# A change to a kernel

A Trainium2 kernel in raw Bass. Each change is traced through the code before it is run; then its result is given, and at the end why.

## The inputs

From the reference program:

~~~python
D_MODEL = 1024
BATCH = 1
SEQ = 256
DEPTH = 2
CHUNK = 64
Q_BLOCK = 128
N_MIXERS = 3
N_HEADS = 16
HEAD_DIM = D_MODEL // N_HEADS
INNER = N_HEADS * HEAD_DIM
IDX_HEADS = 8
IDX_DIM = 64
TOPK_MAX = 256
DIFF_HEADS = N_HEADS // 2
DIFF_DIM = HEAD_DIM
ROPE_THETA = 10000.0
LN_EPS = 1e-5
RMS_EPS = 1e-5
ALPHA = (2.0 * DEPTH) ** 0.25
BETA = (8.0 * DEPTH) ** -0.25
A_IN = 4 * INNER + IDX_HEADS * IDX_DIM + IDX_HEADS + IDX_DIM
B_IN = 4 * INNER
C_IN = 4 * INNER
N_MEM = 256
GRID_W = 64
EPS = 1e-6
FOURIER_GROUPS = 4
FOURIER_GROUP_DIM = D_MODEL // 8
FOURIER_WIDTH = FOURIER_GROUPS * FOURIER_GROUP_DIM
NA_HEADS = 4
NA_HEAD_DIM = D_MODEL // 8
NA_WIDTH = NA_HEADS * NA_HEAD_DIM
NA_KH = 8
NA_KW = 16
AB_IN_WIDTH = FOURIER_WIDTH + 3 * NA_WIDTH
AB_OUT_WIDTH = FOURIER_WIDTH + NA_WIDTH
CONV_WIDTH = 3
XA_HEADS = 4
XA_HEAD_DIM = D_MODEL // XA_HEADS
D_FF = 2 * D_MODEL
N_EVEN = (DEPTH + 1) // 2
N_ODD = DEPTH // 2
_drawn_inputs = setup_inputs
def setup_inputs(seed=0):
    out = dict(first_inputs(seed))
    for name, value in second_inputs(seed + 1).items():
        if name != "x":
            out[name + "_2"] = value
    return out
def setup_inputs(seed=0):
    import zlib
    import numpy as np
    out = dict(_drawn_inputs(seed))
    spreads = {}
    factors = {'rpb_2': 8.0, 'xa_norm_g_2': 3.354, 'ffn_conv_b_2': 3.534}
    for name, (base, spread) in spreads.items():
        noise = np.random.default_rng([zlib.crc32(name.encode()), seed]).standard_normal(out[name].shape)
        drawn = base * np.exp(spread * noise) if base else spread * noise
        out[name] = __import__('jax').numpy.asarray(drawn.astype(out[name].dtype))
    for name, factor in factors.items():
        out[name] = (out[name] * factor).astype(out[name].dtype)
    return out
~~~

## The kernel

This version passes the check below. Parts that the changes do not touch are left out, as marked.

~~~python
import math
from contextlib import ExitStack
import numpy as np
import concourse.bass as bass
from concourse import mybir
F32 = mybir.dt.float32
F32R = mybir.dt.float32r
ALU = mybir.AluOpType
ACT = mybir.ActivationFunctionType
P = 128
D = 1024
S = 256
KT = D // P
CW = 256
# ... lines 15 to 26 left out
XA_SCALE = float(CW) ** -0.5
# ... lines 28 to 45 left out
def schedule():
    phases, at, count = {}, 0, {"act": 0, "dve": 0}
    order = []
    def add(name, chunks, reader, outs=None, deep=1, wide=False, apart=False):
# ... lines 50 to 53 left out
        p.base = count[reader]
        p.end = p.base + p.outs
# ... lines 56 to 58 left out
        p.before = order[-2] if len(order) >= 2 else None
        p.pair = 0 if p.prev is None else p.prev.pair if p.prev.apart else 2 - p.prev.pair
# ... lines 61 to 82 left out
    add("vn", 2, "act", wide=True)
    add("fourier", 0, "dve", 4)
# ... lines 85 to 104 left out
PH, NCHUNK = schedule()
# ... lines 106 to 118 left out
TOKBASE = bases(("qi", 1), ("qa", 2), ("ka", 2), ("va", 2), ("vb0", 1), ("vb1", 1), ("zf", 1), ("vn", 1), ("vx0", 2), ("vx1", 2), ("fd1", 2))
XBASE = bases(*[(u, 4) for u in ("first", "B", "mix0", "xa0", "ffn0", "mix1", "xa1", "ffn1")])
GBASE = bases(("A", 8), ("B", 8), ("ffn0", 8), ("conv", 4), ("ffn1", 8))
YBASE = bases(("A", 8), ("B", 8), ("F", 4), ("N", 4), ("X0", 4), ("ffn0", 8), ("conv", 4), ("X1", 4), ("ffn1", 8))
UBASE = bases(("A", 16), ("N", 4), ("X0", 4), ("X1", 4))
OBASE = bases(("A", 16), ("B", 16), ("F", 4), ("N", 4), ("X0", 4), ("X1", 4))
# ... lines 125 to 131 left out
def build(nc, w, xt, memt, vecs, cst, wkw, dft, rpb, gain, out):
    ctx = ExitStack()
    with ctx:
# ... lines 135 to 145 left out
        yh, yl = [yy[:, q, :, :] for q in range(2)]
# ... lines 147 to 170 left out
        banks = ctx.enter_context(nc.psum_tensor("banks", [P, 8, 512], F32))
        bank = [banks[:, i, :] for i in range(8)]
# ... lines 173 to 183 left out
        def b3(i):
            return bank[i][:, :].rearrange("p (a b) -> p a b", a=2)
# ... lines 186 to 198 left out
        EVEN, ODD = slice(0, P + 1), slice(P + 1, S)
# ... lines 200 to 207 left out
        gain_row = gflat[:, 0:D]
        m_raw = v[:, :, :].rearrange("p a b -> p (a b)").rearrange("p (k s) -> p k s", k=KT)
        FULL = (slice(0, S), slice(S, 2 * S))
        NEAR = (slice(0, P), slice(P, P + S))
        score, selneg = wk(8), wk(9)
        def rows(name):
            return NEAR if name == "A" else FULL
        def depth(name):
            return (3, 4, 5) if name == "A" else (2, 2, 3)
        def probs(name, a):
            return wk((2, 3, 6, 7, 8)[a % 5] if name == "A" else (2, 3, 6)[a % 3])
        EARLY = 5
        OA_FROM, OA_TILES = 9, 4
        FIRST_HALF, B_EARLY, B_LOOP = 5, 11, 15
        IN_PARTS = 13
        third = [qz[:, 12 + 2 * i:14 + 2 * i, :].rearrange("p a b -> p (a b)") for i in range(2)]
        fourth = [qz[:, 8 + 2 * i:10 + 2 * i, :].rearrange("p a b -> p (a b)") for i in range(2)]
        def turned(name, a):
            if name == "A":
                return (wk(4), wk(5), fourth[0], fourth[1])[a % 4]
            return wk(4 + a % 2)
        def turned_kept(name):
            return 4 if name == "A" else 2
        def z_kept(a):
            return (wk(2), wk(3), wk(6), wk(7), third[0])[a % 5]
        def z_args(a):
            return (wk(8), wk(9), third[1], fourth[0])[a % 4]
        def logit_bank(name, a):
            if name == "A":
                if a in (2, 3):
                    return bank[PH["attA"].pair + a % 2]
                if a >= 6:
# ... lines 240 to 245 stand in the diff
        cpad = [work[:, 516 * i:516 * i + 516].rearrange("p (a b) -> p a b", a=2) for i in range(2)]
        raw_full = [sem(f"raw_full{i}") for i in range(RAW_SLOTS)]
        first_half = sem("first_half")
        x_in = [sem(f"x_in{i}") for i in range(2)]
        const_in, kiw_in = sem("const_in"), sem("kiw_in")
        mem_in, m_saved, m_back = sem("mem_in"), sem("m_saved"), sem("m_back")
        k_saved, k_back = sem("k_saved"), sem("k_back")
        rpb_in, dft_in, stored = sem("rpb_in"), sem("dft_in"), sem("stored")
        hi_ready, lo_ready = sem("hi_ready"), sem("lo_ready")
        w_used, tok_full = sem("w_used"), sem("tok_full")
        act_evac, dve_evac = sem("act_evac"), sem("dve_evac")
        evac = {"act": act_evac, "dve": dve_evac}
        filled = sem("filled")
        kiw_full, wi_ready = sem("kiw_full"), sem("wi_ready")
        rope_done, rope_turned, rope_kept = sem("rope_done"), sem("rope_turned"), sem("rope_kept")
        is_full, rel_ready, is_added = sem("is_full"), sem("rel_ready"), sem("is_added")
        x_hi, x_lo = sem("x_hi"), sem("x_lo")
        sq_ready, acc_done, mean_full = sem("sq_ready"), sem("acc_done"), sem("mean_full")
        st_full, st_read, st_pow, st_diag = sem("st_full"), sem("st_read"), sem("st_pow"), sem("st_diag")
        bc_full, rb_ready = sem("bc_full"), sem("rb_ready")
        s_full, s_read, e_done, p_ready = sem("s_full"), sem("s_read"), sem("e_done"), sem("p_ready")
        t_full, t_evac, o_full = sem("t_full"), sem("t_evac"), sem("o_full")
        y_hi, g_lo, gated_b = sem("y_hi"), sem("g_lo"), sem("gated_b")
        low_out = sem("low_out")
        z_hi, z_split, tri_ready = sem("z_hi"), sem("z_split"), sem("tri_ready")
        z_full, z_abs, z_ln, z_sp = sem("z_full"), sem("z_abs"), sem("z_ln"), sem("z_sp")
        z_neg, c_full, z_arg, z_prob = sem("z_neg"), sem("c_full"), sem("z_arg"), sem("z_prob")
        f_full, f_copied, f_mixed, f_joined = sem("f_full"), sem("f_copied"), sem("f_mixed"), sem("f_joined")
        ln_c, ln_g, ln_h = sem("ln_c"), sem("ln_g"), sem("ln_h")
        gate_in, centre_ready, cv_ready = sem("gate_in"), sem("centre_ready"), sem("cv_ready")
        ge_ready, pf_ready = sem("ge_ready"), sem("pf_ready")
        m_hi, m_lo = sem("m_hi"), sem("m_lo")
# ... lines 278 to 293 left out
        def _(sp):
# ... lines 295 to 318 left out
            for t in range(2):
                for b, done in enumerate((fin_act, fin_dve)):
                    sp.wait_ge(done, t + 1)
                    cols = slice(2 * CW * b, 2 * CW * b + 2 * CW)
# ... lines 323 to 327 left out
        def _(pe):
            def enter(p):
                if p.prev is not None and p.prev.apart:
                    pe.wait_ge(evac[p.prev.reader], p.prev.end - 1)
                elif p.before is not None:
                    pe.wait_ge(evac[p.before.reader], p.before.end)
            def first_tiles(name, operand, ready, tiles, halves=(0, 1)):
                p = PH[name]
                oh, ol = [operand[:, q, :, :] for q in range(2)]
                slot, b = p.n0 % 2, b3(p.pair)
                for k in tiles:
# ... lines 339 to 350 left out
            def project(name, operand, ready=None, hooks={}, tile0=0, done=0):
# ... lines 352 to 356 left out
                def round_(i, first, hooks=hooks, ready=ready, last=False):
                    for c in range(per):
# ... lines 359 to 362 left out
                        b = b3(p.pair + o)
                        if p.apart:
                            b = banks[:, p.pair ^ 2 * o:, :]
                            if first and o and eighths == 0:
                                pe.wait_ge(evac[p.prev.reader], p.prev.end)
                        k0 = eighths * KT
                        early = ready if o == 0 else None
                        if eighths == 0 and not first:
                            pe.wait_ge(evac[p.reader], 2 * i + (p.base + o - 1))
                        def product(k, q, j):
                            kk, part = tile0 + k0 + k, slice(j * P, j * P + P)
# ... lines 374 to 376 left out
                            if p.apart:
                                at = slice(S, 2 * S) if q == 2 and apart else slice(0, S)
# ... lines 379 to 390 left out
                        def steps(j, tiles):
                            if early:
                                for k in tiles:
# ... lines 394 to 397 left out
                            for k in tiles:
# ... lines 399 to 409 left out
                        if early:
                            for tiles in ((range(done, KT),) if done else (range(KT - 2), range(KT - 2, KT))):
                                for j in range(2):
                                    if tiles[0] == 0:
                                        split_wait(j)
                                    steps(j, tiles)
# ... lines 416 to 427 left out
                elif hooks or p.base < 2:
# ... lines 429 to 442 left out
            def project_tokens(name, oh, ol, ready=None, hooks={}, tile0=0, order=(0, 1, 2)):
                p = PH[name]
                enter(p)
                for c in range(p.n):
                    n = p.n0 + c
                    slot = n % 2
                    for half in range(2):
# ... lines 450 to 456 left out
                        def product(t, e, q, last):
                            k = 4 * (c % 2) + 2 * half + e
                            mm = pe.matmul(bank[p.pair + t][:, :], (oh, oh, ol)[q][:, tile0 + k, t * P:t * P + P],
                                           (wh, wl, wh)[q][:, slot, half, e * 2 * CW:(e + 1) * 2 * CW],
# ... lines 461 to 466 left out
                        def free(t):
                            if c >= 2 and c % 2 == 0 and half == 0:
                                pe.wait_ge(evac[p.reader], p.base + c - 1 + t)
# ... lines 470 to 486 left out
            def turn_stream(t):
                if t:
                    pe.wait_ge(h_kept, t)
                else:
                    pe.wait_ge(t_evac, UBASE["X1"] + 4)
                    pe.wait_ge(dve_evac, PH["ox1"].end)
# ... lines 493 to 496 left out
            def project_last(ready):
                p = PH["fd1"]
                enter(p)
                for c in range(p.n):
                    n, block, at = p.n0 + c, c // 4, c % 4
                    slot = n % 2
                    if c == 4:
                        pe.wait_ge(evac[p.prev.reader], p.prev.end)
                    for half in range(2):
                        pe.wait_ge(lo_ready, 2 * n + half + 1)
                        for t in range(2):
                            for e in range(2):
# ... lines 509 to 512 left out
                                for q in range(3):
                                    mm = pe.matmul(bank[(p.pair ^ 2 * block) + t][:, :],
                                                   (yh, yh, yl)[q][:, k, t * P:t * P + P],
                                                   (wh, wl, wh)[q][:, slot, half, e * 2 * CW:(e + 1) * 2 * CW],
# ... lines 517 to 536 left out
            def y_ready(key, low, base, tiles):
                return lambda k: ((y_hi, YBASE[key] + k // tiles + 1), (low, base + k // tiles + 1))
            def mixer_ready(k):
                return ((y_hi, YBASE["F"] + k + 1),
                        (dve_evac, (PH["fourier"].base + k if k < 4 else PH["attN"].base + k - 4) + 1))
            def scores(name, a):
# ... lines 543 to 545 left out
                if name[0] == "X":
                    pe.wait_ge(dve_evac, PH["qx" + name[1]].base + a + 1)
                for t in range(2):
                    part = slice(t * P, t * P + P)
                    if name == "N":
# ... lines 551 to 556 left out
            def score_pair(*heads):
                u = UBASE["A"] + heads[-1]
                if heads[0] == 8:
                    pe.wait_ge(act_evac, PH["va"].end)
                if heads[0] == 4:
                    pe.wait_ge(s_read, 2 * (u - 3))
                elif heads[0] >= 6:
                    pe.wait_ge(s_read, 2 * (u - (1 if heads[0] == 6 else 2)))
                for t in range(2):
                    for a in heads:
                        r = slice(HD * (a % 2), HD * (a % 2) + HD)
                        mm = pe.matmul(logit_bank("A", a)[:, NEAR[t]], qz[r, a // 2, t * P:t * P + P],
                                       kt[r, a // 2, 0:S if t else P], start=True, stop=True)
                        if t == 1:
                            mm.then_inc(s_full, 1)
            def turn_probs(name, a):
                u = UBASE[name] + a
                pe.wait_ge(p_ready, 2 * u + 2)
                if a >= 2:
                    pe.wait_ge(t_evac, u - 1)
                pr = probs(name, a)
                near = name == "A"
                for s in range(2):
                    for t in range(s if near else 0, 2):
                        at = 2 * P * s + P * (t - s if near else t)
                        key = rows(name)[t].start + P * s
                        mm = pe.transpose(bank[6 + a % 2][:, at:at + P], pr[:, key:key + P], ident)
                mm.then_inc(t_full, 1)
            def soft_attention(name, heads, value_ops, group, p, values_in):
                u0 = UBASE[name]
                def turn(a):
                    turn_probs(name, a)
                def values(a):
# ... lines 590 to 598 stand in the diff
                def value_pair(a):
                    pe.wait_ge(t_evac, u0 + a + 2)
                    g = a // 2
                    if g >= 2:
                        pe.wait_ge(dve_evac, p.base + g - 1)
                    b = bank[p.pair + g % 2]
                    for late in range(2):
                        for head in (a, a + 1):
                            r, cols, pr = slice(HD * (head % 2), HD * (head % 2) + HD), slice(HD * head, HD * head + HD), turned(name, head)
                            if late:
                                pe.matmul(b[r, P:S], v[:, 1, cols], pr[:, S:S + P], start=False, stop=True).then_inc(o_full, 1)
                            else:
                                pe.matmul(b[r, 0:S], v[:, 0, cols], pr[:, 0:S], start=True, stop=False)
                turns, _, sums = depth(name)
                if name == "A":
                    for t in range(EARLY, heads + sums):
                        if t >= OA_FROM and t % 2 and (t - OA_FROM) // 2 < OA_TILES:
                            if t == OA_FROM:
                                pe.wait_ge(act_evac, PH["va"].end)
                            first_tiles("oa", yy, y_ready("A", g_lo, GBASE["A"], 1), [(t - OA_FROM) // 2])
                        if t < heads + turns:
                            turn(t - turns)
                        if t == EARLY + 1:
                            pe.wait_ge(act_evac, PH[values_in].end)
                            pe.wait_ge(s_read, 2 * (u0 + 3) + 2)
                            enter(p)
                        if t % 2 and t + 1 < heads:
                            score_pair(t + 1, t + 2)
                        if t % 2 == 0:
                            value_pair(t - sums - 1)
                    return
                for t in range(2, heads + sums):
# ... lines 631 to 634 left out
                    if t == sums:
                        enter(p)
                        pe.wait_ge(act_evac, PH[values_in].end)
# ... lines 638 to 667 left out
            def indexer_heads(a):
# ... lines 669 to 673 left out
                for t in range(2):
                    for head in (a, a + 1):
                        r = slice(HD * (head % 2), HD * (head % 2) + HD)
# ... lines 677 to 703 left out
            def second_scores():
                pe.wait_ge(act_evac, PH["ga"].end)
# ... lines 706 to 715 left out
            LATE = slice(P, S)
            def z_scores(*heads):
                if heads[0] % 4 == 0:
                    pe.wait_ge(act_evac, PH["qkb"].base + heads[0] // 2 + 2)
                if heads[0] >= 2:
                    pe.wait_ge(z_neg, heads[-1] - 1)
                for late in range(2):
                    for a in heads:
                        b, r = logit_bank("B", a), slice(HD * (a % 2), HD * (a % 2) + HD)
# ... lines 725 to 751 left out
            def z_values(a):
                if a in (0, 8):
                    pe.wait_ge(act_evac, PH["vb1" if a else "vb0"].end)
                pe.wait_ge(z_prob, a + 2)
                g = a // 2
                if g >= 2:
                    pe.wait_ge(dve_evac, pb.base + g - 1)
                b = bank[pb.pair + g % 2]
                for part in range(3):
                    for head in (a, a + 1):
                        r, cols, pr = slice(HD * (head % 2), HD * (head % 2) + HD), slice(HD * head, HD * head + HD), z_args(head)
# ... lines 763 to 796 left out
                    z_values(t - 6)
            project("ob", yy, y_ready("B", g_lo, GBASE["B"], 1))
            project("kx1", yy, tile0=KT, hooks=layer_norm_hooks("1"))
            project_tokens("zf", xh, xl, x_ready("mix0"), {(0, 1, 1): lambda: stats("mix0"), (1, 1, 0): lambda: bcast("mix0")})
            project("qn", xx)
            project("kn", xx)
            project_tokens("vn", xh, xl)
            pe.wait_ge(dve_evac, PH["kn"].end)
            for a in range(2):
                scores("N", a)
            pe.wait_ge(act_evac, PH["zf"].end)
            pe.wait_ge(dft_in, 16)
            pf = PH["fourier"]
            enter(pf)
            def f_tokens(g):
                if g >= 2:
                    pe.wait_ge(f_copied, g - 1)
                for t in range(2):
                    mm = pe.matmul(bank[6 + g % 2][:, 0:S], u_tok[:, t, g * P:g * P + P], dft_s[:, t, :],
                                   start=(t == 0), stop=(t == 1))
                mm.then_inc(f_full, 1)
            def f_channels(g):
                pe.wait_ge(f_copied, g + 1)
                if g >= 2:
                    pe.wait_ge(f_mixed, g - 1)
                b = bank[pf.pair + g % 2]
                pe.matmul(b[:, EVEN], dft_c[:, 0:P], wk(8 + g % 2)[:, EVEN], start=True, stop=True)
                pe.matmul(b[:, ODD], dft_c[:, P:S], wk(8 + g % 2)[:, ODD], start=True, stop=True).then_inc(o_full, 1)
            for g in range(5):
                if g < 4:
                    f_tokens(g)
                if g >= 1:
# ... lines 829 to 835 stand in the diff
                    project("cb", xx, x_ready("mix1"), hooks=norm_hooks("mix1"))
                    project("cc", xx)
                    project("cu", xx)
                    pe.wait_ge(m_back, 32)
                project_tokens("vx" + l, yh, yl, tile0=KT)
                if l == "1":
                    project("oc", yy, y_ready("conv", g_lo, GBASE["conv"], 2))
                def first_scores(a, l=l):
                    if a == 0:
                        pe.wait_ge(k_back, 16 * int(l) + 16)
                        pe.wait_ge(rb_ready, RBS["xa" + l] + 1)
                    scores("X" + l, a)
                project("qx" + l, xx, x_ready("xa" + l),
                        hooks={**norm_hooks("xa" + l), (2, 1, 3): lambda: first_scores(0),
# ... lines 850 to 856 stand in the diff
                if l == "0":
                    project("fg0", xx)
                    project("fd0", yy, y_ready("ffn0", g_lo, GBASE["ffn0"], 2))
                else:
                    project("fg1", xx, hooks={(0, 1, 2): lambda: turn_stream(0), (1, 1, 2): lambda: turn_stream(1)})
                    project_last(y_ready("ffn1", g_lo, GBASE["ffn1"], 2))
        @block.scalar
        def _(act):
            chain = Chain(act, chain_act)
            def hi(h_):
                if h_ >= 2 * NCHUNK:
                    return
                n, j = divmod(h_, 2)
                if h_ == 0:
                    act.wait_ge(first_half, 16)
                elif j == 0 or h_ == 1:
                    act.wait_ge(raw_full[n % RAW_SLOTS], 16 * (n // RAW_SLOTS + 1))
                if h_ >= 4:
                    act.wait_ge(w_used, h_ - 3)
                act.activation(wh[:, n % 2, j, :], raw[:, n % RAW_SLOTS, j, :], ACT.Copy).then_inc(hi_ready, 1)
            def chunks(name, evacuate=None, split=0, last=None, hold=False, skip=0, between={}, low=None):
                p = PH[name]
                for c in range(p.n):
                    n = p.n0 + c
                    for j in range(2):
                        if c == p.n - 1 and j == 1 and last is not None:
                            last()
                        if 2 * c + j >= split and not (hold and 2 * c + j == 2 * p.n - 1):
                            hi(2 * n + 3 + j)
                        if (c, j) in between:
                            between[c, j]()
                    if low is not None:
                        act.wait_ge(w_used, 2 * n + 2)
                        act.activation(low[:, 2 * c:2 * c + 2, :], apart(p, c)[1], ACT.Copy).then_inc(low_out, 1)
                    if p.wide and evacuate is not None:
                        if c % 2 and c // 2 >= skip:
                            for t in range(2):
# ... lines 894 to 897 left out
                                evacuate(c // 2, t, bank[p.pair + t][:, :])
                    elif c % p.deep == p.deep - 1 and evacuate is not None:
                        if p.reader == "act":
                            act.wait_ge(w_used, 2 * n + 2)
                        evacuate(c // p.deep, b3(p.pair + c // p.deep % 2))
            def rope_raw(u, t, b):
                if u >= 2:
                    act.wait_ge(rope_done, unit_done(u - 2))
                act.activation(wk(4 + u % 2), b, ACT.Copy).then_inc(act_evac, 1)
            def rope_keep(turned, dst):
                act.wait_ge(rope_turned, turned)
                for i in range(2):
                    ins = act.activation(dst[:, 2 * i:2 * i + 2, :], b3(6 + i), ACT.Copy)
# ... lines 911 to 916 left out
            def x_high(c, gain):
                if gain is None:
                    ins = act.activation(xh[:, 2 * c:2 * c + 2, :], h[:, 2 * c:2 * c + 2, :], ACT.Copy)
                else:
                    for m in (2 * c, 2 * c + 1):
                        ins = act.activation(xh[:, m, :], h[:, m, :], ACT.Copy, scale=vc(gain, m))
                ins.then_inc(x_hi, 1)
            def residual(name, stat, gain, split=0):
                p = PH[name]
                for c in range(p.n):
# ... lines 927 to 934 left out
                    if complete(p, c):
                        act.wait_ge(dve_evac, p.base + o + 1)
# ... lines 937 to 944 left out
            def spread(name, dst=rb):
                act.wait_ge(bc_full, POW[name] + 1)
                act.activation(dst[:, :], bank[5][:, 0:S], ACT.Copy).then_inc(rb_ready, 1)
# ... lines 948 to 957 left out
            def turned_out(name, a):
# ... lines 959 to 962 left out
                act.activation(turned(name, a)[:, 0:n], bank[6 + a % 2][:, 0:n], ACT.Copy).then_inc(t_evac, 1)
            def soft_attention(name, heads, high, lag, start=1):
# ... lines 965 to 971 left out
                hi(2 * PH["att" + name].n0 + 2)
# ... lines 973 to 978 left out
            def keep_indexer():
                rope_keep(2, qi)
                act.wait_ge(rope_turned, 3)
                act.activation(ki, bank[5][:, 0:S], ACT.Copy).then_inc(rope_kept, 1)
# ... lines 983 to 1007 left out
            def columns(c):
                return slice(2 * CW * c, 2 * CW * c + 2 * CW)
            def v_copy(c, t, b):
                act.activation(v[:, t, columns(c)], b, ACT.Copy).then_inc(act_evac, 1)
            def k_copy(c, b):
                act.activation(kt[:, 2 * c:2 * c + 2, :], b, ACT.Copy).then_inc(act_evac, 1)
            def gate(c, b):
                act.activation(gt[:, 2 * c:2 * c + 2, :], b, ACT.Silu).then_inc(act_evac, 1)
            def ga(c, b):
                gate(c, b)
                for m in (2 * c, 2 * c + 1):
                    ins = act.activation(yh[:, KT + m, :], m_raw[:, m, :], ACT.Copy, scale=vc("mem", m))
# ... lines 1020 to 1034 left out
            act.wait_ge(dve_evac, PH["attA"].end)
            act.wait_ge(y_hi, YBASE["A"] + 7)
            act.activation(yh[:, 7, :], wk(11)[:, 0:S], ACT.Copy).then_inc(y_hi, 1)
            act.wait_ge(m_lo, 4)
            act.dma_start(m_scratch[0], yh[:, KT:, :].bitcast(F32).rearrange("p k s -> p (k s)")).then_inc(m_saved, 16)
            act.dma_start(m_scratch[1], yl[:, KT:, :].bitcast(F32).rearrange("p k s -> p (k s)")).then_inc(m_saved, 16)
# ... lines 1041 to 1058 left out
            def shifted(l, tiles, gain, stat):
                i = int(l)
                for m in tiles:
# ... lines 1062 to 1069 left out
            def saving(l, evacuate):
                def f(c, *where):
                    evacuate(c, *where)
                    if c == 0 and where[:-1] != (0,):
                        act.wait_ge(dve_evac, PH["kx" + l].end)
                        act.dma_start(k_scratch[int(l)], kt[:, :, :].rearrange("p k s -> p (k s)")).then_inc(k_saved, 16)
                return f
            def q_scaled(c, b):
                act.activation(qz[:, 2 * c:2 * c + 2, :], b, ACT.Copy, scale=HD ** -0.5).then_inc(act_evac, 1)
            def silu(c):
                act.wait_ge(dve_evac, PH["gb"].base + c + 1)
                g = gt[:, 2 * c:2 * c + 2, :]
                act.activation(g, g, ACT.Silu).then_inc(gated_b, 1)
            def keys_out():
                act.wait_ge(dve_evac, PH["kx0"].end)
# ... lines 1085 to 1090 left out
            act.activation(tri_r[:, :], c_("tri"), ACT.Copy).then_inc(tri_ready, 1)
            act.wait_ge(filled, 1)
            act.activation(ones_r[:, :], ones[:, :], ACT.Copy).then_inc(tri_ready, 1)
# ... lines 1094 to 1134 left out
            def scaled_tokens(dst):
                def f(c, t, b):
                    act.wait_ge(st_pow, POW["mix0"] + 1)
                    act.activation(dst[:, t, columns(c)], b, ACT.Copy, scale=rt[:, t:t + 1]).then_inc(act_evac, 1)
                return f
            def memory_values(c, t, b):
                act.activation(v[:, t, columns(c)], b, ACT.Copy, scale=rt_m[:, t:t + 1]).then_inc(act_evac, 1)
            chunks("zf", saving("1", scaled_tokens(u_tok)))
            spread("mix0")
            chunks("qn", low=qz)
            act.wait_ge(k_saved, 32)
            chunks("kn", low=kt)
            chunks("vn", scaled_tokens(v), hold=True)
            for t in range(2):
                exponentials("N", t)
            pf = PH["fourier"]
            for g in range(6):
                if g < 4:
                    act.wait_ge(f_full, g + 1)
                    if g >= 2:
                        act.wait_ge(o_full, OBASE["F"] + g - 1)
                    act.activation(wk(8 + g % 2)[:, 0:S], bank[6 + g % 2][:, 0:S], ACT.Copy).then_inc(f_copied, 1)
                if 1 <= g < 5:
                    a = g - 1
                    act.wait_ge(o_full, OBASE["F"] + a + 1)
                    if a >= 2:
                        act.wait_ge(f_joined, a - 1)
                    act.activation(f_sums(a), bank[pf.pair + a % 2][:, 0:S], ACT.Copy).then_inc(f_mixed, 1)
                if g >= 2:
                    a = g - 2
                    act.wait_ge(f_joined, a + 1)
                    act.activation(yh[:, a, :], f_out(a), ACT.Copy).then_inc(y_hi, 1)
            def plain_high(name, heads, tiles, first):
                p = PH["att" + name]
                def f(t):
                    if t >= 4:
# ... lines 1171 to 1177 stand in the diff
            residual("oab", "xa0", "xa0")
            def stream_turned(t):
                act.wait_ge(h_turned, t + 1)
                for b in range(2):
                    ins = act.activation(z_tok[:, t, columns(b)], bank[6 + b][:, :], ACT.Copy)
                ins.then_inc(h_kept, 1)
            def last():
                p = PH["fd1"]
                for c in range(p.n):
                    for j in range(2):
                        if 2 * c + j >= 2:
                            hi(2 * (p.n0 + c) + 3 + j)
                    if c % 4 == 3:
                        b = c // 4
                        for t in range(2):
                            act.wait_ge(dve_evac, p.base + 2 * b + t + 1)
                            act.activation(wk(t), z_tok[:, t, columns(b)], ACT.Square, scale=D ** -0.5,
                                           accum_out=ssq[:, t, b:b + 1]).then_inc(ssq_ready, 1)
                for t in range(2):
                    act.wait_ge(fin_pow, t + 1)
                    o = out_tok[:, t, columns(0)]
                    act.activation(o, o, ACT.Copy, scale=rt[:, t:t + 1]).then_inc(fin_act, 1)
            def products(key, name, l=None, meanwhile=None):
                p = PH[name]
                taps, tiles = ("fconv" + l, 16) if l else ("conv_c", 8)
                def centre(c):
                    cv, cp = wk3(3 + c % 2), cpad[c % 2]
                    if l:
                        act.wait_ge(dve_evac, p.base + c + 1)
                    else:
                        act.wait_ge(gate_in, c + 1)
                        if c >= 2:
                            act.wait_ge(pf_ready, CBASE[key] + c - 1)
                    for j in range(2):
                        m = 2 * c + j
                        if l:
                            ins = act.activation(cv[:, j, :], cp[:, j, 1:S + 1], ACT.Identity, scale=vc(taps, tiles + m),
                                                 bias=vc("fbias" + l, m))
                        else:
                            ins = act.activation(cv[:, j, :], cp[:, j, 1:S + 1], ACT.Copy, scale=vc(taps, tiles + m))
# ... lines 1218 to 1225 left out
                def high(c):
                    act.wait_ge(pf_ready, CBASE[key] + c + 1)
                    act.activation(yh[:, 2 * c:2 * c + 2, :], wk3(7 + c % 2), ACT.Copy).then_inc(y_hi, 1)
# ... lines 1229 to 1250 left out
            for l in "01":
                if l == "1":
# ... lines 1253 to 1255 left out
                    for part, y_ in enumerate((yh, yl)):
# ... lines 1257 to 1261 left out
                    def first_memory_values():
                        for t in range(2):
# ... lines 1264 to 1267 left out
                            memory_values(0, t, bank[PH["vx1"].pair + t][:, :])
# ... lines 1269 to 1275 left out
                chunks("qx" + l, spreading("xa" + l), hold=True, low=qz,
                       between={(3, 1): lambda: exponentials("X" + l, 0)})
                soft_attention("X" + l, 4, plain_high("X" + l, 4, 2, 0), 4)
# ... lines 1279 to 1286 left out
        def _(dve):
# ... lines 1288 to 1300 left out
            def chunks(name, evacuate=None, between=None, split=0, middle=None, hold=False, after=None, ahead=None):
                p = PH[name]
                for c in range(p.n):
# ... lines 1304 to 1313 left out
                    if c % p.deep == p.deep - 1 and evacuate is not None:
                        dve.wait_ge(w_used, 2 * n + 2)
                        evacuate(c // p.deep, apart(p, c) if p.apart else b3(p.pair + c // p.deep % 2))
                    if between is not None:
                        between(c)
            def rotated(src, dst, cos, sin, heads, done):
# ... lines 1320 to 1323 left out
                for q in range(2):
                    to, frm = slice(32 * q, 32 * q + 32), slice(32 - 32 * q, 64 - 32 * q)
# ... lines 1326 to 1371 left out
            def residual(name, use, gain, alpha=None, split=0):
                p = PH[name]
                for c in range(p.n):
# ... lines 1375 to 1380 left out
                    if complete(p, c):
                        o = place(p, c)[0]
                        dve.wait_ge(w_used, 2 * n + 2)
                        hc, b = h[:, 2 * o:2 * o + 2, :], b3(p.pair + o % 2)
                        if p.apart:
# ... lines 1386 to 1388 left out
                            dve.tensor_tensor(hc, parts[-1], hc, ALU.add).then_inc(dve_evac, 1)
                        elif alpha is None:
                            dve.tensor_tensor(hc, b, hc, ALU.add).then_inc(dve_evac, 1)
                        else:
                            hf = hc.rearrange("p a b -> p (a b)")
                            dve.scalar_tensor_tensor(hf, hf, alpha, bank[p.pair + o % 2][:, :], ALU.mult,
                                                     ALU.add).then_inc(dve_evac, 1)
# ... lines 1396 to 1414 left out
                    dve.tensor_scalar(pr[:, at], pr[:, at], erec[:, u, q:q + 1], None, ALU.mult).then_inc(p_ready, 1)
            def soft_attention(name, heads, bias, scale, extra, lag, start=2, done=1):
                for t in range(start, heads + lag):
                    if t < heads:
                        logits(name, t, bias(t), scale)
                    if name == "A":
                        if t < heads + 2:
                            normalise(name, t - 2)
                    elif done < t < heads + 1:
                        normalise(name, t - 1)
                    extra(t)
                if name == "A":
                    dve.wait_ge(y_hi, YBASE["A"] + 8)
                    dve.wait_ge(g_lo, GBASE["A"] + 7)
                    dve.tensor_tensor(yl[:, 7, :], wk(11)[:, 0:S], yh[:, 7, :].bitcast(F32), ALU.subtract).then_inc(g_lo, 1)
                lo(2 * PH["att" + name].n0 + 2)
            def gated(key, p, lag):
                def f(t):
                    if t >= lag and (t - lag) % 2 == 0 and (t - lag) // 2 < 8:
                        g = (t - lag) // 2
                        dve.wait_ge(o_full, OBASE[key] + 2 * g + 2)
                        if g >= 2:
                            dve.wait_ge(g_lo, GBASE[key] + g - 1)
                        if key == "B":
                            dve.wait_ge(gated_b, g // 2 + 1)
                        dve.tensor_tensor(wk(10 + g % 2)[:, 0:S], bank[p.pair + g % 2][:, 0:S], gt[:, g, :],
                                          ALU.mult).then_inc(dve_evac, 1)
                return f
            def plain_low(name, tiles, first):
                p = PH["att" + name]
                def f(t):
                    if t >= 4:
# ... lines 1447 to 1453 stand in the diff
            x_low(0, "first", None)
            x_low(1, "first", None)
            lo(1)
            x_low(2, "first", None)
            x_low(3, "first", None)
            lo(2)
            def add_head(a):
                dve.wait_ge(rel_ready, a + 1)
                for t in range(2):
                    if a >= 1:
                        dve.wait_ge(is_added, 2 * a - 1 + t)
                    else:
                        dve.wait_ge(wi_ready, 1)
                    start = score[:, NEAR[t]] if a else adm[:, t, 0:S if t else P]
                    dve.scalar_tensor_tensor(score[:, NEAR[t]], wk(6 + a % 2)[:, NEAR[t]], wi[:, t, a:a + 1],
                                             start, ALU.mult, ALU.add).then_inc(is_added, 1)
            def in_order(table):
                def f(c, j):
                    for call, *args in table.get((c, j), ()):
                        call(*args)
                return f
            def pick(c):
                if c == 0:
                    dve.wait_ge(is_added, 2 * IH)
                both(*[dve.max(top8[:, t, :], score[:, NEAR[t]]) for t in range(2)])
                both(*[dve.match_replace(score[:, NEAR[t]], top8[:, t, :], score[:, NEAR[t]], TAKEN) for t in range(2)])
            chunks("qi")
            chunks("qa", after=in_order({
                (0, 0): [(rotate, 0)], (0, 1): [(rotate, 1), (rotate_keys,)], (2, 0): [(rotate, 2), (add_head, 0)],
                (2, 1): [(rotate, 3), (add_head, 1)], (3, 0): [(add_head, 2)], (3, 1): [(add_head, 3)]}))
            chunks("ka", after=in_order({
                (0, 0): [(rotate, 4), (add_head, 4)], (0, 1): [(rotate, 5), (add_head, 5)], (1, 0): [(add_head, 6)],
                (2, 0): [(add_head, 7), (rotate, 6)], (2, 1): [(rotate, 7)], (3, 0): [(pick, 0)], (3, 1): [(pick, 1)]}))
            assert TOPK == 8 * 8
            def memory_low(c):
                dve.wait_ge(m_hi, c + 1)
                for m in (2 * c, 2 * c + 1):
                    ins = dve.scalar_tensor_tensor(yl[:, KT + m, :], m_raw[:, m, :], vc("mem", m),
                                                   yh[:, KT + m, :].bitcast(F32), ALU.mult, ALU.subtract)
# ... lines 1493 to 1508 left out
            def layer_norm(l, filler, use, gain):
                i = int(l)
                p = PH[filler]
                for c in range(p.n):
# ... lines 1513 to 1537 left out
                    dve.tensor_tensor(kt[:, 2 * c:2 * c + 2, :], b3(p.pair + c % 2),
                                      rb_m[:, :].unsqueeze(1).broadcast_to([P, 2, S]), ALU.mult).then_inc(dve_evac, 1)
            residual("oa", None, None, ALPHA)
            layer_norm("0", "kx0", "B", None)
            def gates_summed(c, b):
                dve.wait_ge(low_out, LBASE["gb"] + c + 1)
                g = gt[:, 2 * c:2 * c + 2, :]
                dve.tensor_tensor(g, b[0], g, ALU.add).then_inc(dve_evac, 1)
# ... lines 1546 to 1591 left out
            def times_rb(dst, name=None, low=None):
                def f(c, b):
# ... lines 1594 to 1600 left out
                    dve.tensor_tensor(d, b, rb[:, :].unsqueeze(1).broadcast_to([P, 2, S]), ALU.mult).then_inc(dve_evac, 1)
# ... lines 1602 to 1608 left out
            chunks("vn", hold=True)
            dve.wait_ge(bias_ready, 8)
            for a in range(2):
                logits("N", a, nabias_of(a), NA_SCALE)
            for a in range(2):
                normalise("N", a)
            pf = PH["fourier"]
            for g in range(5):
                if g < 4:
                    dve.wait_ge(f_mixed, g + 1)
                    if g >= 2:
                        dve.wait_ge(y_hi, YBASE["F"] + g - 1)
                        dve.wait_ge(dve_evac, pf.base + g - 1)
# ... lines 1622 to 1625 left out
                if g >= 1:
                    a = g - 1
                    dve.wait_ge(y_hi, YBASE["F"] + a + 1)
                    dve.tensor_tensor(yl[:, a, :], f_out(a), yh[:, a, :].bitcast(F32), ALU.subtract).then_inc(dve_evac, 1)
            soft_attention("N", 4, lambda a: nabias_of(a), NA_SCALE, plain_low("N", 1, 4), 4, done=2)
            residual("oab", "xa0", "xa0")
            def convolution(key, c, taps, tiles):
# ... lines 1633 to 1636 left out
                for j in range(2):
                    ins = dve.scalar_tensor_tensor(cv[:, j, :], cp[:, j, 2:S + 2], vc(taps, 2 * tiles + 2 * c + j),
# ... lines 1639 to 1645 left out
            def last_low(key, c):
                dve.wait_ge(y_hi, YBASE[key] + c + 1)
                dve.wait_ge(g_lo, GBASE[key] + c)
                dve.tensor_tensor(yl[:, 2 * c:2 * c + 2, :], wk3(7 + c % 2), yh[:, 2 * c:2 * c + 2, :].bitcast(F32),
                                  ALU.subtract).then_inc(g_lo, 1)
            def convolved(name, key, evacuate, taps, tiles):
                p = PH[name]
                for c in range(p.n):
                    n = p.n0 + c
                    lo(2 * n + 3)
                    if c >= 1:
                        convolution(key, c - 1, taps, tiles)
                    lo(2 * n + 4)
                    dve.wait_ge(w_used, 2 * n + 2)
                    evacuate(c, b3(p.pair + c % 2))
                if key == "conv":
                    lo(2 * (p.n0 + p.n) + 3)
                    lo(2 * (p.n0 + p.n) + 4)
                    convolution(key, p.n - 1, taps, tiles)
                    lo(2 * (p.n0 + p.n) + 5)
                else:
                    convolution(key, p.n - 1, taps, tiles)
# ... lines 1668 to 1672 left out
            def last():
                p = PH["fd1"]
                def cols(b):
                    return slice(2 * CW * b, 2 * CW * b + 2 * CW)
                def add_up(b, t):
# ... lines 1678 to 1681 left out
                    dve.tensor_tensor(z_tok[:, t, cols(b)], bank[(p.pair ^ 2 * b) + t][:, :], z_tok[:, t, cols(b)],
                                      ALU.add).then_inc(dve_evac, 1)
                def with_gain(b, t):
                    dve.wait_ge(dve_evac, p.base + 2 * b + t + 1)
# ... lines 1686 to 1713 left out
            for l in "01":
                if l == "1":
# ... lines 1716 to 1719 left out
                    def scaled(c, b):
                        if c >= 2:
                            dve.wait_ge(gate_in, c - 1)
                        dve.tensor_tensor(wk3(5 + c % 2), b, rb[:, :].unsqueeze(1).broadcast_to([P, 2, S]),
                                          ALU.mult).then_inc(dve_evac, 1)
# ... lines 1725 to 1732 left out
                def queries(c, b, l=l):
                    times_rb(qz, "xa" + l, low="qx" + l)(c, b)
                    if c == 2:
                        logits("X" + l, 0, zeros, XA_SCALE)
                def second_logits(c, l=l):
                    if c == 3:
                        normalise("X" + l, 0)
                        logits("X" + l, 1, zeros, XA_SCALE)
                chunks("qx" + l, queries, middle=second_logits, split=1, hold=True)
                soft_attention("X" + l, 4, lambda a: zeros, XA_SCALE, plain_low("X" + l, 2, 0), 4)
# ... lines 1743 to 1747 left out
                def gate_chunk(c, b):
                    dve.tensor_tensor(cpad[c % 2][:, :, 1:S + 1], b, rb[:, :].unsqueeze(1).broadcast_to([P, 2, S]),
                                      ALU.mult).then_inc(dve_evac, 1)
# ... lines 1751 to 1756 left out
        def _(pool):
# ... lines 1758 to 1774 left out
            def stream(name):
                def source(c):
                    pool.wait_ge(dve_evac, PH[name].base + c + 1)
# ... lines 1778 to 1786 left out
            def gated_parts(key, g):
                pool.wait_ge(dve_evac, PH["att" + key].base + g + 1)
                pool.tensor_copy(yh[:, g, :], wk(10 + g % 2)[:, 0:S]).then_inc(y_hi, 1)
                pool.wait_ge(y_hi, YBASE[key] + g + 1)
                pool.tensor_tensor(yl[:, g, :], wk(10 + g % 2)[:, 0:S], yh[:, g, :].bitcast(F32),
# ... lines 1792 to 1796 left out
            def product_low(key, c):
                pool.wait_ge(y_hi, YBASE[key] + c + 1)
                pool.tensor_tensor(yl[:, 2 * c:2 * c + 2, :], wk3(7 + c % 2), yh[:, 2 * c:2 * c + 2, :].bitcast(F32),
# ... lines 1800 to 1841 left out
            for c in range(5):
                if c < 4:
                    pool.wait_ge(dve_evac, PH["cu"].base + c + 1)
# ... lines 1845 to 1876 left out
    before = np.concatenate([p[:, None] < s[None, :], p[:, None] < p[None, :]], 1)
# ... lines 1878 to 1897 left out
def kernel(**inputs):
# ... lines 1899 to 1903 left out
    def cols(a, lo, hi):
        return [tiled(a[r:r + D, c:c + CW]).reshape(P, KT, 2, P).transpose(0, 2, 1, 3).reshape(P, 2, HALF)
                for c in range(lo, hi, CW) for r in range(0, a.shape[0], D)]
    def wide(a, lo, hi):
        return [tiled(a[r:r + D // 2, c:c + 2 * CW]).reshape(P, 2, HALF)
                for c in range(lo, hi, 2 * CW) for r in range(0, a.shape[0], D // 2)]
# ... lines 1910 to 1960 left out
~~~

## The check

Each version is built for the chip and then run in the instruction-level simulator with its race detector on. The run must end, and the outputs must be finite and agree with the reference within bounds. A version can fail by a data race, a semaphore race, a deadlock, NaN or inf, wrong values, a read of memory that it has not written, or a refusal by the build. The simulator fills memory that was never written with NaN and refuses most reads of bytes that still belong to an earlier tile. The race detector takes semaphore waits and drains, with what follows from them, as order. Queue order serves between TensorE's matmuls and transposes, except in the row-tile case below; on another engine it does not order a compute instruction's write after an earlier compute instruction's read, whatever the distance. It also counts as data races, when nothing orders them, two engines on one PSUM bank and 32-partition quadrant, reads included; two matmuls from different row tiles of one tiling mode into one bank and quadrant; and two Pool instructions in which different Q7 cores both read or both write the same 16 partitions, the cores being counted from each operand's start partition. A wait on an engine's compute instruction covers its earlier compute instructions. Most reads of SBUF or PSUM bytes last written under another tensor's name are refused, padding included.

## Change 1, to the kernel above

~~~diff
--- before.py
+++ after.py
@@ -240,6 +240,11 @@
                     return (bank[4], bank[5], bank[PH["va"].pair + 1])[a % 3]
                 return bank[4 + a % 2]
             return bank[4 + a % 2]
+        def value_bank(name, a):
+            pair = PH["att" + name].pair
+            if name == "N":
+                return b3(pair + a % 2)[:, a // 2:a // 2 + 1, :]
+            return b3((pair, pair + 1, PH["o" + name.lower()].pair + 1, pair)[a])
         def apart(p, o):
             q = p.pair ^ 2 * (o % 2)
             return banks[:, q:q + 2, 0:S], banks[:, q:q + 2, S:2 * S]
@@ -590,9 +595,11 @@
                     u = u0 + a
                     pe.wait_ge(t_evac, u + 1)
                     g = a // group
-                    if a % group == 0 and g >= 2:
-                        pe.wait_ge(dve_evac, p.base + g - 1)
-                    for o, sl in value_ops(a, p.pair + g % 2):
+                    if name[0] == "X" and a == 2:
+                        pe.wait_ge(dve_evac, PH["q" + name.lower()].end)
+                    if name[0] == "X" and a == 3:
+                        pe.wait_ge(dve_evac, p.base + 1)
+                    for o, sl in value_ops(a):
                         pe.matmul(o, v[:, 0, sl], wk(4 + a % 2)[:, 0:S], start=True, stop=False)
                         mm = pe.matmul(o, v[:, 1, sl], wk(4 + a % 2)[:, S:2 * S], start=False, stop=True)
                     mm.then_inc(o_full, 1)
@@ -829,7 +836,7 @@
                     f_channels(g - 1)
             pn = PH["attN"]
             soft_attention("N", 4,
-                           lambda a, b: [(bank[b][:, 0:S], slice(P * a, P * a + P))], 1, pn, "vn")
+                           lambda a: [(value_bank("N", a)[:, 0, :], slice(P * a, P * a + P))], 1, pn, "vn")
             project("oab", yy, mixer_ready)
             for l in "01":
                 if l == "1":
@@ -850,7 +857,8 @@
                                (3, 1, 3): lambda: first_scores(1)})
                 pa = PH["attX" + l]
                 soft_attention("X" + l, 4,
-                               lambda a, b: [(b3(b)[:, j, :], slice(CW * a + P * j, CW * a + P * j + P)) for j in range(2)],
+                               lambda a, l=l: [(value_bank("X" + l, a)[:, j, :], slice(CW * a + P * j, CW * a + P * j + P))
+                                               for j in range(2)],
                                1, pa, "vx" + l)
                 project("ox" + l, yy, y_ready("X" + l, dve_evac, pa.base, 2))
                 project("fu" + l, xx, x_ready("ffn" + l), hooks=norm_hooks("ffn" + l))
@@ -1171,7 +1179,7 @@
                         a = t - 4
                         act.wait_ge(o_full, OBASE[name] + a + 1)
                         act.activation(yh[:, first + tiles * a:first + tiles * a + tiles, :],
-                                       b3(p.pair + a % 2)[:, 0:tiles, :], ACT.Copy).then_inc(y_hi, 1)
+                                       value_bank(name, a), ACT.Copy).then_inc(y_hi, 1)
                 return f
             soft_attention("N", 4, plain_high("N", 4, 1, 4), 4, start=2)
             act.dma_start(kt[:, :, :].rearrange("p k s -> p (k s)"), k_scratch[0]).then_inc(k_back, 16)
@@ -1447,7 +1455,7 @@
                         a = t - 4
                         m = slice(first + tiles * a, first + tiles * a + tiles)
                         dve.wait_ge(y_hi, YBASE[name] + a + 1)
-                        dve.tensor_tensor(yl[:, m, :], b3(p.pair + a % 2)[:, 0:tiles, :], yh[:, m, :].bitcast(F32),
+                        dve.tensor_tensor(yl[:, m, :], value_bank(name, a), yh[:, m, :].bitcast(F32),
                                           ALU.subtract).then_inc(dve_evac, 1)
                 return f
             lo(0)
~~~

### Trace

1. The diff, hunk by hunk.
 - Hunk 1 adds `value_bank(name, a)`. N uses half `a // 2` of bank `pair + a % 2`. X uses whole banks `pair`, `pair + 1`, the `o`-phase's `pair + 1`, then `pair` again.
 - Hunk 2, in PE `values`, removes `if a % group == 0 and g >= 2: pe.wait_ge(dve_evac, p.base + g - 1)`. It adds two waits on `dve_evac`, both only for `name[0] == "X"`, and calls `value_ops(a)`.
 - Hunks 3 and 4 change the N and X lambdas that give the matmul outputs.
 - Hunks 5 and 6 change the PSUM reads in `plain_high` (ScalarE) and `plain_low` (VectorE).

2. Shapes and names. `b3(i)` is [128, 2, 256] over one 2 KiB bank. For N, `value_bank` gives [128, 1, 256], matching `yh[:, first + a:first + a + 1, :]` with `tiles` = 1, and the matmul takes `[:, 0, :]`, 256 columns. For X it gives [128, 2, 256], matching `tiles` = 2. `"o" + "X0".lower()` is `ox0`, which `project("ox" + l, ...)` uses as a phase. N returns before that lookup, so `PH["on"]` is never asked for. The X lambda binds `l` by default. All operands are legal, with one PSUM input per VectorE instruction.

3. X, heads 0 to 3. Head 0 writes `pair`, head 1 `pair + 1`, with `enter(p)` and the `act_evac` wait for `vx` before them. Head 2 writes the second bank of the `ox` pair. By the toggling rule `2 - p.prev.pair` that pair is the other one from `attX`, which the `qx` chunks used if `qx` directly precedes `attX`. The new line `pe.wait_ge(dve_evac, PH["q" + name.lower()].end)` covers VectorE's last read of those chunks. `chunks("qx"...)` on ScalarE has no evacuation of these banks, so VectorE is the reader. This closes.

4. X, head 3 returns to `pair`, used by head 0. The wait is `dve_evac >= p.base + 1`, the increment of `plain_low` for head 0. That instruction waited `y_hi >= YBASE + 1`, so the ScalarE read of head 0 is also over. Both readers are covered.

5. X, what follows. Does `project("ox")` overwrite head 2's bank too soon? Chunk 0 writes the first bank of its pair, and its `ready` pairs reach `dve_evac >= pa.base + 4` by tile 7 (`k // 2 + 1`). Chunk 1, which takes `pair + 1`, follows in the same stream after those waits, so head 2 has been read. Closed.

6. N, values by hand. `UBASE`, `PH["attN"]` and `group = 1` stay. The banks are: head 0, bank `pair`, columns 0–255; head 1, bank `pair + 1`, columns 0–255; head 2, bank `pair`, columns 256–511; head 3, bank `pair + 1`, columns 256–511. Bytes no longer overlap. The bank and all four 32-partition quadrants do: heads 0 and 2 share one, heads 1 and 3 the other.
 Question on accumulation: head 2's `start=True` clears the bank's written bits, but head 0's group of two matmuls has already ended, so its data stay. No value damage there.

7. Question on concurrency: is the PE write for head 2 ordered after the reads of head 0? With the N path, `values(2)` has only `pe.wait_ge(t_evac, u + 1)`, that is `u0 + 3`; both new waits are skipped since `name[0]` is `"N"`. The removed line gave `dve_evac >= p.base + 1` at `a = 2` and `p.base + 2` at `a = 3`.

8. What does `t_evac = u0 + 3` imply? It is incremented by ScalarE's `turned_out("N", 2)`, which copies the transpose from `turn_probs("N", 2)`. That needs `p_ready >= 2 * u + 2` for head 2. On VectorE, `soft_attention("N", 4, ..., 4, done=2)` runs: t = 2, `logits(2)`; t = 3, `logits(3)`, `normalise(2)`; t = 4, `normalise(3)` and then `extra(4)`, which is `plain_low` for head 0; t = 5, head 1; t = 6, head 2; t = 7, head 3. So head 2's `p_ready` comes at t = 3, before VectorE reads head 0's bank at t = 4.

9. Could the preceding PE work supply the order? `turn(3)` precedes or accompanies `values(2)` on PE (depth is (2, 2, 3)); it waits for head 3's `p_ready`, from `normalise(3)`. In the t = 4 trip that call stands before `extra(t)`, so even this does not cover `plain_low` for head 0. `turn_probs` also waits `t_evac >= u - 1`, a ScalarE count.

10. Could ScalarE carry VectorE's completion? `plain_high` waits `o_full` and increments `y_hi`; it has no `dve_evac` wait. The body of `turned_out` (lines 959–962) is partly left out, as are the exact ScalarE and PE loop lines; the printed parts show no wait on VectorE's low-part count. At best, ScalarE's own read of head 0 comes before `turned_out(2)` in its queue. VectorE's read begins only after that `y_hi` increment, and it stays unordered against PE.

11. Consequence. `dve.tensor_tensor(yl[:, m, :], value_bank(name, a), ...)` for head 0 reads bank `pair`, while PE's `values(2)` can write columns 256–511 of that bank on the same partitions. The Trainium skill's page on PSUM states that a TensorE write and a VectorE read of one bank and quadrant collide even at disjoint columns. The check counts this as a race. Heads 3 and 1 repeat it in `pair + 1`: `values(3)` waits `t_evac = u0 + 4`, which depends on `normalise(3)` at t = 4, while VectorE reads head 1 at t = 5.

12. After N: `project("oab", yy, mixer_ready)` waits on `attN`'s `dve_evac` per tile up to `attN.base + 4`, but that comes after the N values and cannot order them.

13. Weighing. The X banks are each closed by a wait. The N path lost the bank wait and kept only byte-disjointness, which is not enough for PSUM. Nothing in it would hang, refuse to build or leave memory unwritten, and values would be right if the timing did not collide. The forecast is a PSUM bank conflict between TensorE's head 2 values and VectorE's low part of head 0 in `attN`.

Verdict before the run: it fails with a data race (chance of passing: 5 in 100).

### Result

The version failed with a data race.

~~~text
PsumBankConflict: PSUM bank conflict (core 0): PE WRITE(banks) and the earlier Activation READ(banks) both use PSUM bank 0, partitions 0-31, and nothing orders them: the earlier instruction is Activation instruction #387 and engine PE is only synchronized with Activation instructions through #386.
Prior Instruction I-7176 : ACT Activation wait:S[o_full]>=37 out=[dt.float32r@yy_set+1024:[[8192, 128], [1, 256]]] in=[dt.float32@banks_set:[[4096, 128], [1, 256]], 0, 1, 0] func=ActivationFunctionType.Copy  update:S[y_hi]++1
Current Instruction I-3004 :  PE Matmult wait:S[t_evac]>=19 out=[dt.float32@banks_set+256:[[4096, 128], [1, 256]]] in=[dt.float32@work_set+2048:[[6144, 128], [1, 256]], dt.float32@v_set+256:[[2048, 128], [1, 128]]] start_tensor_calc=True stop_tensor_calc=False tile_size=(128, 128) tile_position=(0, 0) 
~~~

## Trying a fix

Step 7 found the removed wait. `o_full>=37` with `yy_set+1024` is `plain_high`'s head 0 read; `t_evac>=19` with `banks_set+256` is PE's head 2 write, both in bank 0. ScalarE's #387 lies beyond PE's #386, so step 10's hope fails too. N needs its reuse wait back.

~~~diff
--- before.py
+++ after.py
@@ -596,4 +596,6 @@
                     pe.wait_ge(t_evac, u + 1)
                     g = a // group
+                    if name == "N" and a >= 2:
+                        pe.wait_ge(dve_evac, p.base + a - 1)
                     if name[0] == "X" and a == 2:
                         pe.wait_ge(dve_evac, PH["q" + name.lower()].end)
~~~

Head 2 now waits for `p.base + 1` and head 3 for `p.base + 2`, the counts of the removed wait at group 1, so no new deadlock is expected. `plain_low` follows `y_hi`, so each count covers both readers of the bank. The half-bank layout and the X banks stay. The remaining risk is the X path, which this fault hid: head 2 borrows a bank whose last reads rest partly on left-out lines. Chance of passing: 90 in 100.

The patched version passed the check.

The run confirms that N's restored wait removes the reported conflict; the patched version was not run on a chip. It cures heads 2 and 3 with no more order than their bank reuse needs. It gives up N's part of the change: the half-bank layout stays but no longer spares N a wait. "PE's #386" is not a PE instruction: #386 is the last Activation instruction that PE is synchronized with. The X hunks were not tested alone.

## Why change 1 failed

The rule that decides the case is the PSUM page's and the check's: two engines on one bank and quadrant conflict even at disjoint columns. Before the change, the removed wait on `dve_evac` held head 2 until `plain_low` had read head 0, itself after `plain_high`'s `y_hi`. A chip would be harmed whenever the accesses overlap: the page measures `PSUM_COLLISION` and wrong reads for a TensorE write against a ScalarE read.

The trace in hindsight. The forecast of a data race was right. Steps 6 and 7 decided it: shared bank, skipped waits. Steps 11 and 13 name VectorE's read of head 0 as the victim; that pair is unordered too, but the message reports ScalarE's read.

Step 10, "At best, ScalarE's own read of head 0 comes before `turned_out(2)`", was a guess over left-out lines, and the message shows that PE's waits do not reach that read.

Step 3 is false in "has no evacuation of these banks": `chunks("qx" + l, ..., low=qz` makes ScalarE copy `apart(p, c)[1]` out of those banks. VectorE's wait on that copy is likely in the left-out lines of `times_rb`.

The second place, heads 1 and 3, is covered in the patched version by the same added line at `a` = 3.

To carry over. When a change packs two heads into halves of one PSUM bank and drops the bank's reuse wait, check that every ScalarE and VectorE read of the first half is ordered before the TensorE write of the second wherever they share a 32-partition quadrant; disjoint columns do not suffice.
